# A change to a kernel

A Trainium2 kernel in raw Bass. Each change is traced through the code before it is run; then its result is given, and at the end why.

## The inputs

From the reference program:

~~~python
D_MODEL = 1024
BATCH = 1
SEQ = 512
DEPTH = 1
GRID_W = 64
CTX_LEN = 256
HEAD_DIM = 64
ATTN_Q_HEADS = 8
ATTN_KV_HEADS = 2
ATTN_GROUP = ATTN_Q_HEADS // ATTN_KV_HEADS
WINDOW = 128
ATTN_BLOCK = 128
ROPE_BASE = 10000.0
DN_HEADS = 8
DN_HEAD_DIM = 64
CONV_W = 3
CHUNK = 64
N_DIR = 2
D_FF = 4 * D_MODEL
EPS = 1e-6
NEG_INF = -1e30
ATTN_WIDTH = ATTN_Q_HEADS * HEAD_DIM
KV_WIDTH = ATTN_KV_HEADS * HEAD_DIM
DN_WIDTH = DN_HEADS * DN_HEAD_DIM
IN_SPLITS = (ATTN_WIDTH, KV_WIDTH, KV_WIDTH, DN_WIDTH, DN_WIDTH, DN_WIDTH, DN_WIDTH,
             N_DIR * DN_HEADS, N_DIR * DN_HEADS, D_MODEL, D_MODEL)
IN_WIDTH = 4 * DN_WIDTH + ATTN_WIDTH + 2 * KV_WIDTH + 2 * N_DIR * DN_HEADS + 2 * D_MODEL
DEPTH_2 = 2
POOL_WIDTH = 512
POOL_WINDOWS = (2, 4, 8, 16)
POOL_GROUPS = len(POOL_WINDOWS)
POOL_GC = POOL_WIDTH // POOL_GROUPS
N_HEADS = 4
V_DIM = 2 * HEAD_DIM
QK_WIDTH = N_HEADS * 2 * HEAD_DIM
ATTN_WIDTH_2 = N_HEADS * V_DIM
MIX_WIDTH = POOL_WIDTH + ATTN_WIDTH_2
def setup_inputs(seed=0):
    out = dict(first_inputs(seed))
    for name, value in second_inputs(seed + 1).items():
        if name != "x":
            out[name + "_2"] = value
    return out
def setup_inputs(seed=0):
    import zlib
    import numpy as np
    out = dict(_drawn_inputs(seed))
    spreads = {}
    factors = {'ctx': 3.89,
     'g_norm1': 2.672,
     'q_norm_g': 8.0,
     'k_norm_g': 8.0,
     'attn_sink': 8.0,
     'dn_norm_g': 5.29,
     'g_mix_2': 7.854,
     'g_mlp_2': 4.124,
     'lam_q2_2': 5.594,
     'g_subln_2': 22.165}
    for name, (base, spread) in spreads.items():
        noise = np.random.default_rng([zlib.crc32(name.encode()), seed]).standard_normal(out[name].shape)
        drawn = base * np.exp(spread * noise) if base else spread * noise
        out[name] = __import__('jax').numpy.asarray(drawn.astype(out[name].dtype))
    for name, factor in factors.items():
        out[name] = (out[name] * factor).astype(out[name].dtype)
    return out
~~~

## The kernel

This version passes the check below. Parts that the changes do not touch are left out, as marked.

~~~python
from contextlib import ExitStack
from itertools import cycle
import numpy as np
import concourse.bass as bass
from concourse import mybir
F32 = mybir.dt.float32
F32R = mybir.dt.float32r
BF16 = mybir.dt.bfloat16
ALU = mybir.AluOpType
ACT = mybir.ActivationFunctionType
AXX = mybir.AxisListType.X
P = 128
KT = 8
T = 512
TC = 256
# ... lines 16 to 32 left out
    at, out = 0, {}
# ... lines 34 to 37 left out
class Sig:
    def __init__(self, handle):
        self.handle, self.n, self.at, self.counting = handle, 0, {}, True
    def __call__(self, name=None, by=1):
        self.n += by
        self.at[name] = self.n
        return self.handle, by
    def also(self, name):
        self.at[name] = self.n
# ... lines 47 to 53 left out
class Banks:
    def __init__(self, views, by):
        self.views, self.by, self.at = views, by, {}
        self.restart()
    def restart(self):
        self.n, self.tenant, self.use = 0, [None] * 8, range(8)
    def take(self, name, among=None, width=1):
        among = list(among or self.use)
        b = among[self.n % len(among)]
        self.n += 1
        old = {self.tenant[x] for x in range(b, b + width)} - {None}
        for x in range(b, b + width):
            self.tenant[x] = name
        self.at[name] = b
        return [s[o] for o in sorted(old, key=str) for s in self.by if o in s.at]
# ... lines 69 to 73 left out
def build(nc, I, out):
    ctx = ExitStack()
    with ctx:
# ... lines 77 to 80 left out
        hi, lo = sig("piece_hi"), sig("piece_lo")
        acc = sig("tensor_done")
# ... lines 83 to 92 left out
        hh = sb("hh", [P, 2, KT, T], F32R)
# ... lines 94 to 100 left out
        rs = sb("rs", [P, T])
        sq = sb("sq", [P, 2, T])
        mi = sb("mi", [P, 16])
        REST = 18432
# ... lines 105 to 111 left out
        gg, yy = region([("gg", [P, 2, KT, T], F32R), ("yy", [P, 2, KT, T], F32R)])
        ar2, _, hc2, ctx2 = region([("ar2", [P, REST - 6144], F32), ("gap2", [P, 8], F32),
                                    ("hc2", [P, 2, KT, TC], F32R), ("ctx2", [P, KT, TC], F32)])
        g2, _, gc2 = region([("g2", [P, 2, KT, T], F32R), ("gapc", [P, 8], F32), ("gc2", [P, 2, KT, TC], F32R)])
        psum = [ctx.enter_context(nc.psum_tensor(f"ps{i}", [P, 1024], F32)) for i in range(4)]
        ps = Banks(psum, (act, dve))
# ... lines 118 to 125 left out
        def Q(name):
            a, w = po[name]
            return par1[:, a:a + w]
# ... lines 129 to 133 left out
        def pair(tile, k, sl=slice(None)):
            return tile[:, 0, k, sl], tile[:, 1, k, sl]
        def of(tile, at=0, sl=slice(None)):
            return lambda k: pair(tile, at + k, sl)
        def col(v, k):
            return v[:, k:k + 1]
# ... lines 140 to 156 left out
        def dense(name, src, kt=KT, cols=512, pk=KT, pc=128):
            s = comes(name, src, kt * cols)
            wv = raw[:, s, 0:kt * cols].rearrange("p (k c) -> p k c", k=kt)
            for k in range(0, kt, pk):
                for c in range(0, cols, pc):
                    pieces.append((name, s, wv[:, k:k + pk, c:c + pc], pk, pc))
# ... lines 163 to 175 left out
        for i in range(4):
            dense(f"w1{i}", I["w_1"][i])
# ... lines 178 to 181 left out
        dense("dz", I["w_1"][4])
        let_go("scr2")
        ada1 = hold("ada1")
        dense("mg0", I["w_mg"][0], cols=384)
        let_go("scr")
        for i in range(1, 8):
            dense(f"mg{i}", I["w_mg"][i], cols=384)
        for i in range(2):
            dense(f"out{i}", I["w_out"][i])
        let_go("ada1")
        def mlp_blocks(tag, w1, w2):
            for q in range(4):
                for n, w in (("u", w1), ("d", w2)):
                    for i in range(2):
                        dense(f"{tag}{n}{2 * q + i}", w[2 * q + i])
        tile_piece = {}
        def columns(name, slot, tiles_of):
            wv = raw[:, slot, :].rearrange("p (k c) -> p k c", k=KT)
            for c, tile in tiles_of:
                tile_piece[tile] = len(pieces)
# ... lines 202 to 212 stand in the diff
            c = comes(f"{tag}c", w[2], 4096)
            columns(f"{tag}c", c, [(0, (l, "q", 3)), (1, (l, "u", 2)), (2, (l, "u", 1)), (3, (l, "u", 0))])
        mlp_blocks("m0", I["w_mlp1"], I["w_mlp2"])
        slot2, soft2 = [None, None], [None, None]
        ada_slot = None
        for l in range(2):
            in_blocks(l, I[f"w_in2_{l}"])
            dense(f"o{l}0", I[f"w_out2_{l}"][0])
            let_go(f"att{l}")
            let_go(f"mix{l}")
            dense(f"o{l}1", I[f"w_out2_{l}"][1])
            if l == 0:
                ada_slot = hold("ada_slot")
            mlp_blocks(f"m{l + 1}", I[f"w_m1_{l}"], I[f"w_m2_{l}"])
            if l == 0:
                let_go("ada_slot")
        load_slot = {x[0]: x[1] for x in loads}
        load_before = {x[0]: x[4] for x in loads}
        first = {}
        for n, x in enumerate(pieces):
            first.setdefault(x[0], n)
        final = {x[0]: n for n, x in enumerate(pieces)}
        def w_of(n):
            _, _, _, pk, pc = pieces[n]
            return [ws[:, n % WSN, h, 0:pk * pc].rearrange("p (k c) -> p k c", k=pk) for h in range(2)]
        def sync_x(e, i):
            e.dma_start(xT[:, 4 * i:4 * i + 4, :], I["xT"][:, 4 * i:4 * i + 4, :]).then_inc(*come[f"x{i}"]("in", 16))
        def sync_loads(e):
            sync_x(e, 0)
            for name, k, src, w, before in loads:
# ... lines 243 to 246 left out
                if before in final:
                    e.wait_ge(*lo[final[before]])
                elif before is not None:
                    e.wait_ge(*(dve if before in ("ada1", "mix0", "mix1", "ada_slot") else acc)[before])
                if src is not None:
                    e.dma_start(raw[:, k, 0:w], src).then_inc(*raw_in[k](name, 16))
        done = {"hi": 0, "lo": 0}
        def split_hi(e, upto):
            while done["hi"] <= min(upto, len(pieces) - 1):
                n = done["hi"]
                done["hi"] += 1
                e.wait_ge(*raw_in[pieces[n][1]][pieces[n][0]])
                if n >= WSN:
                    e.wait_ge(*acc["used", n - WSN])
                e.activation(w_of(n)[0], pieces[n][2], ACT.Copy).then_inc(*hi(n))
        def split_lo(e, upto):
            while done["lo"] <= min(upto, len(pieces) - 1):
                n = done["lo"]
                done["lo"] += 1
                e.wait_ge(*hi[n])
                h, l = w_of(n)
                e.tensor_tensor(l, pieces[n][2], h.bitcast(F32), ALU.subtract).then_inc(*lo(n))
# ... lines 269 to 280 left out
        def pe_piece(e, n):
            e.wait_ge(*hi[n])
            e.wait_ge(*lo[n])
            h, l = w_of(n)
            return lambda k: (h[:, k, :], l[:, k, :])
        def pe_tile(e, n, groups, kt=KT, middle=None):
            lhs = pe_piece(e, n)
            for i, (name, rhs, w, ready) in enumerate(groups):
                for t in ps.take(name):
                    e.wait_ge(*t)
                product(e, ps[name][:, 0:w], lhs, rhs, kt, name, ready, middle if i == len(groups) - 1 else None)
            acc.also(("used", n))
        def pe_tiles(e, ns, names, rhs, w, order, ready):
            lhs = [pe_piece(e, n) for n in ns]
            for name in names:
                for t in ps.take(name):
                    e.wait_ge(*t)
            for i, k in order:
                e.wait_ge(*dve[ready, k])
                (lh, ll), (rh, rl) = lhs[i](k), rhs(k)
                o = ps[names[i]][:, 0:w]
                e.matmul(o, lh, rh, start=k == 0, stop=False)
                e.matmul(o, lh, rl, start=False, stop=False)
                m = e.matmul(o, ll, rh, start=False, stop=k == KT - 1)
                if k == KT - 1:
                    m.then_inc(*acc(names[i]))
        by_feature = [(i, k) for k in range(KT) for i in range(2)]
# ... lines 308 to 329 left out
        def dve_silu_c(e, tag, c, u, o, waits):
# ... lines 331 to 333 left out
            e.scalar_tensor_tensor(u, c, 0.0, u, ALU.min, ALU.subtract).then_inc(*dve((tag, "u2")))
# ... lines 335 to 388 left out
        def pe_stat(e, tag, n, bufs, among=None):
            for t in ps.take((tag, "st"), among):
                e.wait_ge(*t)
            e.wait_ge(*dve[tag, "sum", KT - 2])
            e.matmul(ps[tag, "st"][:, 0:n], ones[:, :], bufs[0], start=True, stop=False)
            e.wait_ge(*act[tag, "sq", KT - 1])
            e.matmul(ps[tag, "st"][:, 0:n], ones[:, :], bufs[1], start=False, stop=True).then_inc(*acc((tag, "st")))
        def act_root(e, name, o, src, scale):
            e.activation(o, src, ACT.Ln, scale=scale, bias=eps[0:o.shape[0], :]).then_inc(*act(name))
            e.wait_ge(*act.prev())
            e.activation(o, o, ACT.Exp, scale=-0.5).then_inc(*act((name, "root")))
        def act_rms(e, tag, n, o):
            e.wait_ge(*acc[tag, "st"])
            act_root(e, (tag, "st"), o, ps[tag, "st"][:, 0:n], 1.0 / 1024)
            act.also((tag, "rs"))
# ... lines 404 to 407 left out
        def act_norm(e, tag, bv, dst, bufs, ks=range(KT)):
            for k in ks:
                e.wait_ge(*dve[tag, "y", k])
                e.activation(dst[:, 0, k, :], bufs[k % 4], ACT.Identity, bias=bv(k)).then_inc(*act((tag, "hi", k)))
# ... lines 412 to 417 stand in the diff
            for k in range(KT + 2):
                yield
                if k < KT:
                    if k >= 4:
                        e.wait_ge(*dve[tag, k - 4])
                    e.scalar_tensor_tensor(bufs[k % 4], x[:, k, :], av(k), r, ALU.mult, ALU.mult).then_inc(
                        *dve((tag, "y", k)))
                if k >= 2:
                    e.wait_ge(*act[tag, "hi", k - 2])
                    e.scalar_tensor_tensor(dst[:, 1, k - 2, :], bufs[(k - 2) % 4], bv(k - 2),
                                           dst[:, 0, k - 2, :].bitcast(F32), ALU.add, ALU.subtract).then_inc(
                        *dve((tag, k - 2)))
        def act_head(e, name, dst, src, s, square, waits=()):
# ... lines 431 to 433 left out
            i = e.activation(dst, src, ACT.Copy)
# ... lines 435 to 438 left out
            e.activation(s, src, ACT.Square).then_inc(*act(name))
# ... lines 440 to 466 left out
        A1, A1c, A2, A2c = (mvec[:, 8 * i:8 * i + 8] for i in range(4))
# ... lines 468 to 553 left out
        def dve_first_gain(e, o, i, j):
            e.wait_ge(*dve["mod", i])
            e.scalar_tensor_tensor(o[:, 4 * i - 8:4 * i - 4], mod[:, 4 * i:4 * i + 4, j], 1.0,
                                   Q("gn1")[:, 4 * i - 8:4 * i - 4], ALU.add, ALU.mult).then_inc(*dve(("gain", i, j)))
        def vector_in(e):
            def y(k):
                if k >= 4:
                    e.wait_ge(*dve["x1", k - 4])
                e.scalar_tensor_tensor(bufs_x[k % 4], xT[:, k, :], gain1(k), rs[:, :], ALU.mult, ALU.mult).then_inc(
                    *dve(("x1", "y", k)))
            def low(k):
                e.wait_ge(*act["x1", "hi", k])
                e.scalar_tensor_tensor(hh[:, 1, k, :], bufs_x[k % 4], sh1(0)(k), hh[:, 0, k, :].bitcast(F32), ALU.add,
                                       ALU.subtract).then_inc(*dve(("x1", k)))
# ... lines 568 to 574 left out
            e.wait_ge(*act["x1", "rs"])
# ... lines 576 to 612 left out
        def pe_first_part(e, name, k):
            n, src, w, ready = first_tiles[name]
            if k == 0:
                e.wait_ge(*hi[n])
                e.wait_ge(*lo[n])
# ... lines 618 to 628 left out
        def pe_v_turn(e):
            for name, src, tiles, at in (("vt", "v", 4, 0), ("vtc", "vc", 2, 512)):
                e.wait_ge(*act[src])
# ... lines 632 to 687 left out
        def dve_conv(e, n, m, j, k, dst):
            w, src, c = Q("convw"), ps[n, m, k], dst.shape[1]
# ... lines 690 to 698 left out
        def scalar_qkv(e):
# ... lines 700 to 707 left out
            e.activation(ea, Q("alog")[0:32, :], ACT.Exp).then_inc(*act("ea"))
            for i, (name, x, n) in enumerate(ab_x):
                e.wait_ge(*acc[name])
                e.activation(x, ps[name][0:48, 0:n], ACT.Identity, bias=Q("dtb")[0:48, :]).then_inc(*act(name))
# ... lines 712 to 742 left out
        def vector_qkv(e):
# ... lines 744 to 746 left out
            e.tensor_scalar(qg8, Q("qg"), 0.125, None, ALU.mult).then_inc(*dve("qg8"))
            e.tensor_scalar(Q("convw"), Q("convw"), 0.5, None, ALU.mult).then_inc(*dve("convw"))
            e.wait_ge(*dve["convw"])
            for i, (name, x, n) in enumerate(ab_x):
                s = ab_s[i]
                e.wait_ge(*act[name, "sp"])
                e.scalar_tensor_tensor(x[32:48, :], x[32:48, :], 0.0, s[32:48, :], ALU.min, ALU.subtract).then_inc(
# ... lines 754 to 871 left out
        def pe_flow_part(e, f, k, banks):
            i, g = flows[f]
            n, m, _, _, dst = flow(f)
            if k == 0:
                if g == 0:
                    e.wait_ge(*hi[7 + i])
                    e.wait_ge(*lo[7 + i])
# ... lines 879 to 919 left out
        def act_attention_exp(e, j):
# ... lines 921 to 927 left out
            e.activation(es, Q("sink")[:, h:h + 1], ACT.Exp, bias=nm).then_inc(*act(("a1e", j)))
# ... lines 929 to 978 left out
        def dve_masks(e):
            e.wait_ge(*acc[load_before["att"]])
# ... lines 981 to 983 left out
            e.tensor_scalar(nsink, Q("sink"), -1.0, None, ALU.mult).then_inc(*dve("nsink"))
# ... lines 985 to 1050 left out
        def vector_gates(e):
            e.wait_ge(*acc["gate"])
            e.wait_ge(*dve[("q", 3), "end"])
            e.tensor_copy(rs[:, 0:192], ps_gate()).then_inc(*dve("gate"))
        def vector_decays(e):
# ... lines 1056 to 1058 left out
            e.tensor_tensor(flat(tail), ps_decay(96, 192), flat(Gc), ALU.subtract).then_inc(*dve("decay"))
# ... lines 1060 to 1074 left out
        def pe_tokens(e, i):
            src, srcc, _, n2 = turned[i]
# ... lines 1077 to 1354 left out
        def vector_delta(e):
# ... lines 1356 to 1359 left out
            e.wait_ge(*(lo[final[before]] if before in final else acc[before]))
# ... lines 1361 to 1371 left out
        def dve_step(e, s, step):
            A, V, Xt, IT = tA[s % 2], tV[s % 2], tXt[s % 3], tIT[s % 3]
            latent = s >= 4
            if step == "differences":
                e.wait_ge(*acc["g", s])
                e.tensor_tensor(sD, rowb(Gc, s), head8(("g", s)), ALU.subtract).then_inc(*dve(("g", s)))
# ... lines 1378 to 1381 left out
            elif step == "to queries" and latent:
                e.tensor_tensor(by_way(IT), masks("mincl"), by_way(sD), ALU.subtract).then_inc(*dve(("ITa", s)))
                dve.also(("differences", s))
            elif step == "A":
                e.wait_ge(*act["E", s])
                e.wait_ge(*acc["kk", s])
                kk = keys_by(("kk", s), 0) if latent else by_way(head8(("kk", s)))
                e.tensor_tensor(by_way(A), by_way(A), kk, ALU.mult).then_inc(*dve(("kk", s)))
                e.wait_ge(*dve.prev())
                e.tensor_tensor(A, A, rowb(bet, s), ALU.mult).then_inc(*dve(("A", s)))
            elif step == "qk" and latent:
                e.wait_ge(*act["IT", s])
                e.tensor_tensor(by_way(IT), by_way(IT), keys_by(("kk", s), 1), ALU.mult).then_inc(*dve(("qk", s)))
                dve.also(("kk", s))
            elif step == "first":
# ... lines 1397 to 1401 left out
                e.tensor_tensor(Xt, i64b, Xt, ALU.subtract).then_inc(*dve(("Xt", s, 0)))
# ... lines 1403 to 1406 left out
            elif step[0] == "z":
                l = int(step[1])
                e.wait_ge(*acc["z", s, l])
                e.tensor_tensor(by_parity(Xt), by_parity(Xt), wide8(("z", s, l)), ALU.subtract).then_inc(*dve(("z", s, l)))
                dve.also(("Xt", s, l))
            elif step == "ks":
# ... lines 1413 to 1421 left out
                e.tensor_tensor(sR, sVb, sR, ALU.subtract).then_inc(*dve(("R", s)))
# ... lines 1423 to 1466 left out
        def gpsimd_delta(e):
            before = load_before["scr"]
            e.wait_ge(*(lo[final[before]] if before in final else acc[before]))
# ... lines 1470 to 1506 left out
        def gpsimd_weights(e, t):
            if t > 1:
                e.wait_ge(*dve["modulated1", t - 2])
            e.dma_start(wada1[t % 2], I["w_ada1"][:, t, :]).then_inc(*wada_in[t % 2](("first", t), 16))
        def dve_modulate(e, t):
            e.wait_ge(*wada_in[t % 2]["first", t])
# ... lines 1513 to 1518 left out
        sz, yd = part(10240, 4, T), part(8192, 4, T)
        def tensor_merge(e):
# ... lines 1521 to 1523 left out
            for r in range(4):
                for t in ps.take(("yd", r)):
                    e.wait_ge(*t)
                e.wait_ge(*dve["of"])
# ... lines 1528 to 1531 left out
                m.then_inc(*acc(("yd", r)))
            acc.also("scr")
            ps.use = range(8)
            for mt in range(8):
                n = first[f"mg{mt}"]
                pe_tile(e, n, [(("ga", mt), of(hh), T, None)])
                pe_tile(e, n + 1, [(("gd", mt), of(hh), T, None)])
                pe_pair(e, n + 2, [(("ba", mt), 0, None if mt else "gga"), (("bd", mt), 4, None if mt else "ggd")])
        def pe_pair(e, n, groups):
            lhs = pe_piece(e, n)
            for name, h0, ready in groups:
                for t in ps.take(name):
                    e.wait_ge(*t)
                product(e, ps[name], lambda k: lhs(h0 + k), of(gg, h0), 4, name, ready)
            acc.also(("used", n))
        def scalar_merge(e):
            silu = act_silu_c(e, "silu_c1", cb1, junk1, [come["cb"]["c1"]])
            for _ in range(3):
                next(silu)
            meet(e, act, "delta")
            e.wait_ge(*dve["ssum"])
            act_root(e, "of", ssum, ssum, 1.0 / 64)
            next(silu, None)
            table(e, SET_SIGMOID)
            for m in range(4):
                split_hi(e, first["dz"] + m + 2)
                e.wait_ge(*acc["dz", m])
# ... lines 1559 to 1564 stand in the diff
                split_hi(e, first[f"mg{mt}"] + 4)
                if mt:
                    e.wait_ge(*dve["yy", mt - 1])
                e.wait_ge(*acc["ga", mt])
                e.activation(sq[:, 0, :], ps["ga", mt], ACT.Sigmoid).then_inc(*act(("ga", mt)))
# ... lines 1570 to 1574 left out
        def vector_merge(e):
# ... lines 1576 to 1580 left out
            next(silu)
            e.wait_ge(*act["of", "root"])
            e.tensor_tensor(of_o, of_o, ssum.rearrange("p (x o) -> p x o", o=1).to_broadcast([P, 32, 64]),
                            ALU.mult).then_inc(*dve("of"))
            next(silu, None)
            tiles = iter(range(32))
            for m in range(4):
                split_lo(e, first["dz"] + m + 2)
                e.wait_ge(*act["sz", m])
                e.tensor_tensor(sz[:, m, :], sz[:, m, :], ps["dz", m], ALU.mult).then_inc(*dve(("dz", m)))
# ... lines 1591 to 1604 stand in the diff
                split_lo(e, first[f"mg{mt}"] + 3)
                dve_modulate(e, next(tiles))
                split_lo(e, first[f"mg{mt}"] + 4)
                e.wait_ge(*act["ga", mt])
                e.wait_ge(*acc["ba", mt])
                e.tensor_tensor(sq[:, 0, :], sq[:, 0, :], ps["ba", mt], ALU.mult).then_inc(*dve(("ba", mt)))
                dve_modulate(e, next(tiles))
# ... lines 1612 to 1617 left out
                e.tensor_tensor(yy[:, 1, mt, :], sq[:, 0, :], yy[:, 0, mt, :].bitcast(F32), ALU.subtract).then_inc(
                    *dve(("yy", mt)))
                dve_modulate(e, next(tiles))
            e.wait_ge(*dve.prev())
            dve_gain(e, A2, mod, 4, 0, Q("gn2"))
            dve.also("ada1")
        SQX = [sq[:, i, :] for i in range(2)]
        SQC = [rs[:, 0:TC], rs[:, TC:T]]
# ... lines 1626 to 1629 left out
        def pe_row_stat(e, tag, row):
            j, _, _, _, w, bufs, bank = row
            pe_stat(e, (*tag, j), w, bufs, (bank,))
# ... lines 1633 to 1653 left out
        def modulation(l, at, n, at_weights, share):
# ... lines 1655 to 1673 left out
            def vector(e):
                silu = dve_silu_c(e, tag, cb, u, cb, [come["cb"][l]])
                todo = list(enumerate(jobs))
                for half in range(128):
                    if half in (7, 11):
                        next(silu, None)
                    n_ops = share(half // 2)[half % 2] if half >= 16 else 0
                    for i, (t, j) in todo[:n_ops]:
# ... lines 1682 to 1686 left out
                        if i == len(jobs) - 1:
                            dve.also(("mods", l))
                            if l:
                                dve.also("ada_slot")
# ... lines 1691 to 1695 left out
        def dve_gains2(e, l):
            md = mods[:, 1 + l, :, :]
            e.wait_ge(*dve["mods", l])
            dve_gain(e, A1, md, 1, 0, Q2("gmix", l))
            dve_gain(e, A1c, md, 1, 1, Q2("gmix", l))
            dve_gain(e, A2, md, 4, 0, Q2("gmlp", l))
# ... lines 1702 to 1707 stand in the diff
            by_size = rows_[::-1]
            def tensor(e, ready):
                beside = aside[3](e) if aside and len(aside) > 3 else iter(())
                for j, h, hid, x, w, bufs, bank in by_size:
                    n = start("u", 0)
                    pe_tiles(e, [n, n + 1], [(tag, "u", 0, m, j) for m in range(2)], of(h), w, by_feature, ready[j])
                for m in range(2):
                    acc.also(("used", start("u", 0) + m))
                for q in range(4):
                    for m in range(8):
                        next(beside, None)
                        if m + 8 * q < 2:
                            continue
                        pe_tile(e, start("u", q) + m, [((tag, "u", q, m, j), of(h), w, None)
                                                       for j, h, hid, x, w, bufs, bank in rows_])
                    for m in range(8):
                        next(beside, None)
                        end = q == 3 and m == 7
                        if end and final:
                            hid = rows_[0][2]
                            pe_tile(e, start("d", q) + m, [((tag, "d", q, m, t), of(hid, 0, TOKENS[t]), TC, None)
                                                           for t in range(2)], middle=lambda: pe_end_stat(e, 0))
                            pe_end_stat(e, 1)
                            return
                        pe_tile(e, start("d", q) + m,
                                [((tag, "d", q, m, j), of(hid), w, (tag, "hid", q, j) if m == 0 else None)
                                 for j, h, hid, x, w, bufs, bank in (by_size if end else rows_)],
# ... lines 1735 to 1741 stand in the diff
                for q in range(4):
                    for m in range(8):
                        split_hi(e, start("u", q) + m + 2)
                        for j, h, hid, x, w, bufs, bank in rows_:
                            r = sq[:, (m + j) % 2, 0:w]
                            e.wait_ge(*acc[tag, "u", q, m, j])
                            i = (8 * q + m) * len(rows_) + j
# ... lines 1749 to 1754 left out
                        next(beside, None)
                    for m in range(8):
                        split_hi(e, start("d", q) + m + 2)
                        if final and q == 3:
                            act_end(e, m, split=m == 7)
                        elif q == 3:
# ... lines 1761 to 1766 stand in the diff
                for q in range(4):
                    for m in range(8):
                        split_lo(e, start("u", q) + m + 2)
                        for row in rows_:
                            j, h, hid, x, w, bufs, bank = row
                            r = sq[:, (m + j) % 2, 0:w]
                            i = (8 * q + m) * len(rows_) + j
                            e.wait_ge(*act[tag, "u", q, m, j])
                            e.tensor_tensor(r, r, r, ALU.mult).then_inc(*dve((tag, "r2", i)))
                            if row is rows_[0]:
                                next(beside, None)
                            e.wait_ge(*act[tag, "hid", q, j, m])
                            e.tensor_tensor(hid[:, 1, m, :], r, hid[:, 0, m, :].bitcast(F32), ALU.subtract).then_inc(
                                *dve(((tag, "hid", q, j), m)))
                            dve.also((tag, "r", i))
                        next(beside, None)
                    for m in range(8):
                        split_lo(e, start("d", q) + m + 2)
                        next(beside, None)
                        if final and q == 3 and m == 7:
                            dve_end_residual(e)
                            return
                        for j, h, hid, x, w, bufs, bank in (by_size if q == 3 and m == 7 else rows_):
# ... lines 1790 to 1795 stand in the diff
            def pe_end_stat(e, t):
                for x in ps.take((tag, "st", t), (7,) if t == 0 else None):
                    e.wait_ge(*x)
                o, (total, square) = ps[tag, "st", t][:, 0:TC], SQX
# ... lines 1800 to 1803 left out
            def act_end(e, m, split):
                if not split:
                    e.wait_ge(*dve[tag, "d", 3, m, 0])
                    act_square(e, (tag, "s", 0), m, xT[:, m, :], SQX)
# ... lines 1808 to 1810 left out
                for t in range(2):
# ... lines 1812 to 1814 left out
                    e.activation(SQX[1][:, TOKENS[t]], xT[:, m, TOKENS[t]], ACT.Square).then_inc(*act((tag, "sq7", t)))
                    e.wait_ge(*acc[tag, "st", t])
                    act_root(e, (tag, "st", t), rs[:, TOKENS[t]], ps[tag, "st", t][:, 0:TC], 1.0 / 1024)
# ... lines 1818 to 1833 left out
        bufs_c2 = [ar2[:, 11264 + 256 * i:11520 + 256 * i] for i in range(4)]
        CS, CN = ("c2", "s"), ("c2", "n")
# ... lines 1836 to 1866 left out
        def vector_beside0(e):
            norm = dve_norm_steps(e, CN, ctx2, rs_c2, lambda k: col(A1c, k), shift_c2, hc2, bufs_c2, CS)
            for half, _ in enumerate(mod_l0[2](e)):
# ... lines 1870 to 1881 left out
                if n == 24:
                    e.wait_ge(*act["lam"])
                    e.tensor_tensor(nlam2, lam[:, :, 1:2], lam[:, :, 0:1], ALU.subtract).then_inc(*dve("nlam"))
# ... lines 1885 to 1894 left out
        def gpsimd_mlp0(e):
            e.wait_ge(*acc["out", 7])
            e.dma_start(ctx2[:, :, :], I["ctxT2"]).then_inc(*come["cx2"]("in", 16))
# ... lines 1898 to 1908 left out
        def second(l):
            last = l == 1
            md = mods[:, 1 + l, :, :]
            slot = slot2[l]
            rsc2 = ar2[:, 11008:11264]
# ... lines 1914 to 1926 left out
            xs, cs = (before, "s", 0), (before, "s", 1)
            tx, tc = (l, "nx"), (CN if l == 0 else (l, "nc"))
            shift = lambda j: lambda k: md[:, k, j:j + 1]
            both_streams = lambda name, m: [((l, name, m, j), of((hh, hc2)[j]), (T, TC)[j], None)
                                            for j in streams_of(name)]
            jobs = [(kind, qb, t4) for t4 in range(4) for kind in range(1 if last else 2) for qb in range(2 if kind else 4)]
# ... lines 1933 to 1936 left out
            streams_of = lambda name: range(2 if name == "k" or not last else 1)
            flows = [(name, m, j) for name, m in (("k", 2), ("q", 2), ("k", 3), ("q", 3), ("u", 2), ("u", 1), ("u", 0))
                     for j in streams_of(name)]
            out_rows = [(0, hh, None, xT, T, SQX, 7)] + ([] if last else [(1, hc2, None, ctx2, TC, SQC, 6)])
# ... lines 1941 to 1959 stand in the diff
                e.wait_ge(*acc[xs, "st"])
                e.dma_start(rope, I["rope2"]).then_inc(*come["rope"](l, 16))
                e.dma_start(wpl, I["w_pool"][l]).then_inc(*come["wpl"](l, 16))
            def rope_dst(name, m):
                return kall[:, m, 256:768] if name == "k" else q2[:, m, :]
            def ctx_dst(name, m):
                return kall[:, m, 0:256] if name == "k" else qc[:, m, :]
            ahead = [("k", 0), ("q", 0), ("k", 1), ("q", 1)]
            U = [3, 2, 1, 0]
            def pe_turn(e, name, m):
# ... lines 1970 to 2012 stand in the diff
                pe_tile(e, tile_piece[l, "q", 1], both_streams("q", 1))
                pe_turn(e, "k", 1)
            def pe_pool(e, m, j, bank=None):
                w = (T, TC)[j]
                e.wait_ge(*dve[l, "y", m, j])
                for t in ps.take((l, "wp", m, j), bank):
# ... lines 2019 to 2021 left out
            def act_keep(e, name, m, j):
                e.wait_ge(*acc[l, name, m, j])
                e.activation(ctx_dst(name, m) if j else rope_dst(name, m), ps[l, name, m, j][:, 0:(T, TC)[j]],
                             ACT.Identity, scale=0.125 if name == "q" else 1.0).then_inc(*act((l, name, m, j)))
            def act_up(e, m, j):
                w = (T, TC)[j]
                e.wait_ge(*acc[l, "u", m, j])
                e.wait_ge(*pool[l, "zero"])
# ... lines 2030 to 2051 stand in the diff
            def pool_up(m, j):
                return (mixp, mixpc)[j][:, m, :]
            def pool_two(j):
                if j:
                    return ar2[:, 11840:12128], soft[:, 3072:3360]
# ... lines 2057 to 2060 left out
            def gpsimd_in2(e):
                e.wait_ge(*lo[final[load_before[f"mix{l}"]]])
# ... lines 2063 to 2065 left out
            def dve_pool_sums(e, m, j):
                cur, L = pool_up(m, j), (T, TC)[j] + 32
                e.wait_ge(*act[l, "u", m, j])
                if m != U[0]:
                    e.wait_ge(*acc[l, "wp", U[U.index(m) - 1], j])
                elif j:
                    e.wait_ge(*lo[final[load_before[f"att{l}"]]])
                else:
                    e.wait_ge(*act[tc, "hi", KT - 1])
                for i in range(m + 1):
                    L -= 1 << i
                    if i:
                        e.wait_ge(*dve.prev())
                    two = pool_two(j)[i % 2]
                    e.tensor_tensor(two[:, 0:L], cur[:, 0:L], cur[:, 1 << i:(1 << i) + L], ALU.add).then_inc(
                        *dve((l, "sums", m, j)))
                    cur = two
            def dve_pool_mean(e, m, j):
                w, win, y = (T, TC)[j], 2 << m, pooled(m, j)
                ed = C("edge").rearrange("p (g e) -> p g e", g=4)
                e.wait_ge(*dve[l, "sums", m, j])
                e.tensor_scalar(y, y, 1.0 / win, None, ALU.mult).then_inc(*dve())
                e.wait_ge(*dve.prev())
                e.tensor_tensor(y[:, 0:8], y[:, 0:8], ed[:, m, 0:8], ALU.mult).then_inc(*dve())
                e.tensor_tensor(y[:, w - 8:w], y[:, w - 8:w], ed[:, m, 8:16], ALU.mult).then_inc(*dve())
                e.wait_ge(*dve.prev())
                e.tensor_tensor(y, y, pool_up(m, j)[:, 16:16 + w], ALU.subtract).then_inc(*dve((l, "y", m, j)))
# ... lines 2093 to 2097 left out
            def dve_turn_sin(e, name, m):
                e.wait_ge(*acc[(l, name, m, 0), "pm"])
                e.wait_ge(*dve.prev())
                e.tensor_tensor(rs[:, :], ps[(l, name, m, 0), "pm"], rope[:, 1, :], ALU.mult).then_inc(
                    *dve(((l, name, m, 0), "pm")))
            def dve_turn_cos(e, name, m):
                x = rope_dst(name, m)
                e.tensor_tensor(x, x, rope[:, 0, :], ALU.mult).then_inc(*dve())
# ... lines 2106 to 2123 stand in the diff
                dve_turn_sin(e, "k", 1)
                dve_turn_cos(e, "k", 1)
                split_lo(e, tile_piece[l, "q", 1] + 3)
            def cols_of(i):
                return TC if jobs[i][0] else 768
# ... lines 2129 to 2227 left out
            def pe_flow_part2(e, f, k):
                name, m, j = flows[f]
                n = tile_piece[l, name, m]
                if k == 0:
                    if j == 0:
                        e.wait_ge(*hi[n])
                        e.wait_ge(*lo[n])
# ... lines 2235 to 2268 left out
            def pe_out_tiles(e, order):
                n = first[f"o{l}0"]
                names = [(l, "out", m, 0) for m in range(2)]
                for i, k in order:
                    if k == OK[0]:
                        e.wait_ge(*hi[n + i])
                        e.wait_ge(*lo[n + i])
# ... lines 2276 to 2358 left out
            def mixed(m, j):
                src = head_out2(m - 4, j) if m >= 4 else pool_up(m, j)[:, 0:(T, TC)[j]]
                return (hc2 if j else hh), src
            def act_mix(e, m, j):
                dst, src = mixed(m, j)
# ... lines 2364 to 2366 left out
                e.activation(dst[:, 0, m, :], src, ACT.Copy).then_inc(*act((l, "mix", m, j)))
            def scalar_attention2(e):
                e.wait_ge(*lo[final[load_before[f"att{l}"]]])
# ... lines 2370 to 2422 left out
            def dve_mix(e, m, j):
                dst, src = mixed(m, j)
                e.wait_ge(*act[l, "mix", m, j])
                e.tensor_tensor(dst[:, 1, m, :], src, dst[:, 0, m, :].bitcast(F32), ALU.subtract).then_inc(
# ... lines 2427 to 2473 left out
            def vector_out2(e):
                split_lo(e, first[f"o{l}0"] + 1)
                meet(e, dve, (l, "attention"))
                for m in range(8):
                    split_lo(e, first[f"o{l}0"] + m + 2)
# ... lines 2479 to 2482 left out
            gains = lambda k: col(A2, k), lambda k: col(A2c, k)
            r_out = rs[:, :], rsc2
            def tensor_mlp(e):
                ps.use = range(8)
                up_down[0](e, [(l, "mx", 0), (l, "mx", 1)])
            def scalar_mlp(e):
                norm_c = lambda ks: act_norm(e, (l, "mx", 1), shift2(md, 1), hc2, bufs_m[1], ks)
                if not last:
                    act_rms(e, (l, "so", 1), TC, rsc2)
                    norm_c(range(0, 3))
                act_rms(e, (l, "so", 0), T, rs[:, :])
                if not last:
                    norm_c(range(3, KT))
                act_norm(e, (l, "mx", 0), shift2(md, 0), hh, bufs_m[0])
                up_down[1](e, (l, "mx", 0))
            def vector_mlp(e):
                for j, h, hid, x, w, bufs, bank in out_rows[::-1]:
                    dve_norm(e, (l, "mx", j), x, r_out[j], gains[j], shift2(md, j), h, bufs_m[j], (l, "so", j))
                up_down[2](e)
# ... lines 2502 to 2508 stand in the diff
                    [vector_head, vector_in2, vector_attention2, vector_out2, vector_mlp],
                    [gpsimd_head, gpsimd_in2, gpsimd_mlp])
        second_block = [second(0), second(1)]
        res = ar2[:, 8192:12288].rearrange("p (t k n) -> p t k n", t=2, k=KT)
        def vector_final(e):
            e.wait_ge(*act["m2", "gained", 6])
            for t in range(2):
                e.wait_ge(*act[("m2", "st", t), "root"])
                r = rs[:, TOKENS[t]]
# ... lines 2518 to 2524 left out
        def sync_out(e):
            for t in range(2):
                for k0, k1, last in ((0, 4, 0), (4, 8, 7)):
                    e.wait_ge(*dve["scaled", t, last])
# ... lines 2529 to 2637 left out
def kernel(**inputs):
# ... lines 2639 to 2654 left out
    aq, ak, av, dq, dk, dv, dz, da, db, ga, gd = (w[:, a:b] for a, b in zip(cut[:-1], cut[1:]))
# ... lines 2656 to 2668 left out
    def rows(v, at=0):
# ... lines 2670 to 2709 left out
~~~

## The check

Each version is built for the chip and then run in the instruction-level simulator with its race detector on. The run must end, and the outputs must be finite and agree with the reference within bounds. A version can fail by a data race, a semaphore race, a deadlock, NaN or inf, wrong values, a read of memory that it has not written, or a refusal by the build. The simulator fills memory that was never written with NaN and refuses most reads of bytes that still belong to an earlier tile.

## Change 1, to the kernel above

~~~diff
--- before.py
+++ after.py
@@ -202,11 +202,10 @@
                 pieces.append((name, slot, wv[:, :, c * 128:c * 128 + 128], KT, 128))
         def in_blocks(l, w):
             tag = f"in{l}"
+            dense(f"{tag}v", w[3], pk=2, pc=512)
             a = comes(f"{tag}a", w[0], 4096)
-            columns(f"{tag}a", a, [(0, (l, "u", 3)), (1, (l, "k", 0)), (2, (l, "q", 0))])
+            columns(f"{tag}a", a, [(0, (l, "u", 3)), (1, (l, "k", 0)), (2, (l, "q", 0)), (3, (l, "k", 1))])
             slot2[l] = hold(f"mix{l}")
-            dense(f"{tag}v", w[3], pk=2, pc=512)
-            columns(f"{tag}a", a, [(3, (l, "k", 1))])
             b = comes(f"{tag}b", w[1], 4096)
             columns(f"{tag}b", b, [(0, (l, "q", 1)), (1, (l, "k", 2)), (2, (l, "q", 2)), (3, (l, "k", 3))])
             soft2[l] = hold(f"att{l}")
@@ -412,6 +411,8 @@
         def dve_norm(e, *args):
             for _ in dve_norm_steps(e, *args):
                 pass
+        def dve_norm_steps_of(*args):
+            return [lambda e: dve_norm_steps(e, *args)]
         def dve_norm_steps(e, tag, x, r, av, bv, dst, bufs, stats=None):
             e.wait_ge(*act[stats or tag, "rs"])
             e.wait_ge(*dve.prev())
@@ -1559,6 +1560,8 @@
                 e.activation(sz[:, m, :], ps["dz", m], ACT.Sigmoid).then_inc(*act(("sz", m)))
                 e.activation(gg[:, 0, m, :], ya[:, m, :], ACT.Copy).then_inc(*act(("gga", m)))
             for r in range(4):
+                if r < 2:
+                    split_hi(e, first["mg0"] + 2 + r)
                 e.wait_ge(*dve["yd", r])
                 e.activation(gg[:, 0, 4 + r, :], yd[:, r, :], ACT.Copy).then_inc(*act(("ggd", r)))
             for mt in range(8):
@@ -1591,14 +1594,19 @@
                 e.wait_ge(*act["gga", m])
                 e.tensor_tensor(gg[:, 1, m, :], ya[:, m, :], gg[:, 0, m, :].bitcast(F32), ALU.subtract).then_inc(
                     *dve(("gga", m)))
-            for r in range(4):
-                e.wait_ge(*acc["yd", r])
-                e.wait_ge(*dve["dz", r])
-                e.scalar_tensor_tensor(yd[:, r, :], ps["yd", r], Q("dng"), sz[:, r, :], ALU.mult, ALU.mult).then_inc(
-                    *dve(("yd", r)))
-                e.wait_ge(*act["ggd", r])
-                e.tensor_tensor(gg[:, 1, 4 + r, :], yd[:, r, :], gg[:, 0, 4 + r, :].bitcast(F32),
-                                ALU.subtract).then_inc(*dve(("ggd", r)))
+            for r in range(5):
+                if r < 4:
+                    e.wait_ge(*acc["yd", r])
+                    e.wait_ge(*dve["dz", r])
+                    e.scalar_tensor_tensor(yd[:, r, :], ps["yd", r], Q("dng"), sz[:, r, :], ALU.mult,
+                                           ALU.mult).then_inc(*dve(("yd", r)))
+                if r:
+                    e.wait_ge(*act["ggd", r - 1])
+                    e.tensor_tensor(gg[:, 1, 3 + r, :], yd[:, r - 1, :], gg[:, 0, 3 + r, :].bitcast(F32),
+                                    ALU.subtract).then_inc(*dve(("ggd", r - 1)))
+                if r == 2:
+                    split_lo(e, first["mg0"] + 2)
+            split_lo(e, first["mg0"] + 3)
             for mt in range(8):
                 split_lo(e, first[f"mg{mt}"] + 2)
                 dve_modulate(e, next(tiles))
@@ -1702,6 +1710,7 @@
             if l == 0:
                 dve_gain(e, A2c, md, 4, 1, Q2("gmlp", l))
         TOKENS = (slice(0, TC), slice(TC, T))
+        begin_context = [None, None]
         def mlp_streams(tag, md, rows_, aside=None, final=False):
             def start(way, q):
                 return first[f"{tag}{way}{2 * q}"]
@@ -1735,7 +1744,6 @@
                                 middle=(lambda: pe_row_stat(e, (tag, "s"), rows_[1])) if end and len(rows_) > 1 else None)
                         if q == 2 and m == 7:
                             ps.use = range(8 - len(rows_))
-                pe_row_stat(e, (tag, "s"), rows_[0])
             def scalar(e, norm):
                 e.wait_ge(*dve[norm, KT - 1])
                 beside = aside[1](e) if aside else iter(())
@@ -1761,6 +1769,8 @@
                             for j, h, hid, x, w, bufs, bank in (by_size if m == 7 else rows_):
                                 e.wait_ge(*dve[tag, "d", q, m, j])
                                 act_square(e, (tag, "s", j), m, x[:, m, 0:w], bufs)
+                                if m == 7 and j:
+                                    begin_context[1][0](e)
                         next(beside, None)
             def vector(e):
                 beside = aside[2](e) if aside else iter(())
@@ -1790,6 +1800,8 @@
                             if q:
                                 e.wait_ge(*dve[tag, "d", q - 1, m, j])
                             dve_residual(e, (tag, "d", q, m, j), x, m, w, gate_col(md, 5, m, j))
+                            if q == 3 and m == 7 and j:
+                                begin_context[1][1](e)
                             if q == 3 and 0 < m < KT - 1:
                                 dve_square_sum(e, (tag, "s", j), m, bufs)
                         next(beside, None)
@@ -1941,19 +1953,27 @@
             bufs_m = mod_bufs(T, ar2[:, 9216:10240]), [ar2[:, 256 * i:256 * i + 256] for i in range(4)]
             rows_ = [(0, hh, g2, xT, T, SQX, 7)] + ([] if last else [(1, hc2, gc2, ctx2, TC, SQC, 6)])
             up_down = mlp_streams(f"m{l + 1}", md, rows_, None if last else mod_l1, last)
+            def act_begin_context(e):
+                act_rms(e, cs, TC, rsc2)
+                act_norm(e, tc, shift(1), hc2, bufs_c2, range(0, 3))
+            norm_context = dve_norm_steps_of(tc, ctx2, rsc2, lambda k: col(A1c, k), shift(1), hc2, bufs_c2, cs)
+            def dve_begin_context(e):
+                norm_context[1:] = [norm_context[0](e)]
+                for _ in range(5):
+                    next(norm_context[1])
+            if l:
+                begin_context[l] = act_begin_context, dve_begin_context
             def scalar_head(e):
-                split_hi(e, tile_piece[l, "u", 3] + 2)
-                if l:
-                    act_rms(e, cs, TC, rsc2)
-                    act_norm(e, tc, shift(1), hc2, bufs_c2, range(0, 3))
-                act_rms(e, xs, T, rs[:, :])
+                split_hi(e, first[f"in{l}v"] + 2)
                 if l:
                     act_norm(e, tc, shift(1), hc2, bufs_c2, range(3, KT))
+                act_rms(e, xs, T, rs[:, :])
                 act_norm(e, tx, shift(0), hh, bufs_x2)
             def vector_head(e):
-                split_lo(e, tile_piece[l, "u", 3] + 2)
+                split_lo(e, first[f"in{l}v"] + 2)
                 if l:
-                    dve_norm(e, tc, ctx2, rsc2, lambda k: col(A1c, k), shift(1), hc2, bufs_c2, cs)
+                    for _ in norm_context[1]:
+                        pass
                 dve_norm(e, tx, xT, rs[:, :], lambda k: col(A1, k), shift(0), hh, bufs_x2, xs)
             def gpsimd_head(e):
                 e.wait_ge(*dve["mods", l])
@@ -1970,43 +1990,43 @@
                 if (name, m) == ("k", 0):
                     e.wait_ge(*come["cst2"]["in"])
                 pe_head_turn(e, (l, name, m, 0), T, rope_dst(name, m), "perm2", act[l, name, m, 0])
+            def pe_values(e, kh, tokens):
+                h, lw = w_of(first[f"in{l}v"] + kh)
+                e.wait_ge(*hi[first[f"in{l}v"] + kh])
+                e.wait_ge(*lo[first[f"in{l}v"] + kh])
+                for i in tokens:
+                    if kh == 0:
+                        for t in ps.take((l, "v", i)):
+                            e.wait_ge(*t)
+                    src, at = (hc2, i * 128) if i < 2 else (hh, (i - 2) * 128)
+                    for k in (2 * kh, 2 * kh + 1):
+                        e.wait_ge(*dve[tc if i < 2 else tx, k])
+                        xh, xl = pair(src, k, slice(at, at + 128))
+                        for a, b in ((xh, h), (xh, lw), (xl, h)):
+                            mm = e.matmul(ps[l, "v", i], a, b[:, k % 2, :], start=k == 0 and a is xh and b is h,
+                                          stop=k == 7 and a is xl)
+                    if kh == 3:
+                        mm.then_inc(*acc((l, "v", i)))
+                if kh == 3:
+                    acc.also(("used", first[f"in{l}v"] + kh))
+                elif 5 in tokens:
+                    mm.then_inc(*acc(("used", first[f"in{l}v"] + kh)))
             def tensor_in2(e):
+                ps.use = range(6)
+                pe_values(e, 0, (0, 1))
+                pe_stat(e, xs, T, SQX, (7,))
+                pe_values(e, 1, (0, 1))
+                pe_values(e, 2, (0, 1))
+                for kh in range(3):
+                    pe_values(e, kh, range(2, 6))
+                pe_values(e, 3, range(6))
                 ps.use = range(8)
-                n = tile_piece[l, "u", 3]
-                cn = [(i, (l, name, m, 1)) for i, (name, m) in enumerate((("u", 3), ("k", 0), ("q", 0)))
-                      if name == "k" or not last]
-                pe_tiles(e, [n + i for i, _ in cn], [name for _, name in cn], of(hc2), TC,
-                         [(i, k) for k in range(KT) for i in range(len(cn))], tc)
-                pe_tiles(e, [n, n + 1], [(l, "u", 3, 0), (l, "k", 0, 0)], of(hh), T, by_feature, tx)
-                for i in range(2):
-                    acc.also(("used", n + i))
-                pe_tiles(e, [n + 2], [(l, "q", 0, 0)], of(hh), T, [(0, k) for k in range(KT)], tx)
-                acc.also(("used", n + 2))
+                pe_tile(e, tile_piece[l, "u", 3], both_streams("u", 3))
+                pe_tile(e, tile_piece[l, "k", 0], both_streams("k", 0))
+                pe_tile(e, tile_piece[l, "q", 0], both_streams("q", 0))
                 pe_turn(e, "k", 0)
-                n = first[f"in{l}v"]
-                for kh in range(4):
-                    h, lw = w_of(n + kh)
-                    e.wait_ge(*hi[n + kh])
-                    e.wait_ge(*lo[n + kh])
-                    for i in range(6):
-                        if kh == 0:
-                            for t in ps.take((l, "v", i)):
-                                e.wait_ge(*t)
-                        src, at = (hc2, i * 128) if i < 2 else (hh, (i - 2) * 128)
-                        for kk in range(2):
-                            k = 2 * kh + kk
-                            xh, xl = pair(src, k, slice(at, at + 128))
-                            for a, b in ((xh, h), (xh, lw), (xl, h)):
-                                mm = e.matmul(ps[l, "v", i], a, b[:, kk, :], start=k == 0 and a is xh and b is h,
-                                              stop=k == 7 and a is xl)
-                        if kh == 3:
-                            mm.then_inc(*acc((l, "v", i)))
-                    if kh < 3:
-                        mm.then_inc(*acc(("used", n + kh)))
-                    else:
-                        acc.also(("used", n + kh))
+                pe_tile(e, tile_piece[l, "k", 1], both_streams("k", 1))
                 pe_turn(e, "q", 0)
-                pe_tile(e, tile_piece[l, "k", 1], both_streams("k", 1))
                 e.wait_ge(*come["wpl"][l])
                 for j in streams_of("u"):
                     pe_pool(e, 3, j)
@@ -2030,22 +2050,15 @@
                 e.activation(pool_up(m, j)[:, 16:16 + w], ps[l, "u", m, j][:, 0:w], ACT.Copy).then_inc(
                     *act((l, "u", m, j)))
             def scalar_in2(e):
-                n = tile_piece[l, "u", 3]
-                if not last:
-                    act_up(e, 3, 1)
-                act_keep(e, "k", 0, 1)
-                if not last:
-                    act_keep(e, "q", 0, 1)
-                act_up(e, 3, 0)
-                act_keep(e, "k", 0, 0)
-                split_hi(e, n + 4)
-                act_keep(e, "q", 0, 0)
-                split_hi(e, n + 7)
+                split_hi(e, tile_piece[l, "k", 0])
                 for i in range(6):
                     e.wait_ge(*acc[l, "v", i])
                     e.activation(vall[:, i, :], ps[l, "v", i], ACT.Copy).then_inc(*act((l, "v", i)))
-                for name, m in ahead[2:]:
-                    split_hi(e, tile_piece[l, name, m] + 2)
+                split_hi(e, tile_piece[l, "q", 0])
+                for j in streams_of("u"):
+                    act_up(e, 3, j)
+                for name, m in ahead:
+                    split_hi(e, tile_piece[l, name, m] + (2 if (name, m) != ("q", 0) else 1))
                     for j in streams_of(name):
                         act_keep(e, name, m, j)
                 split_hi(e, tile_piece[l, "q", 1] + 3)
@@ -2106,18 +2119,17 @@
                 e.wait_ge(*dve.prev())
                 e.tensor_tensor(x, x, rs[:, :], ALU.add).then_inc(*dve(((l, name, m, 0), "end")))
             def vector_in2(e):
-                n = tile_piece[l, "u", 3]
-                split_lo(e, n + 4)
+                split_lo(e, tile_piece[l, "q", 0])
+                for j in streams_of("u"):
+                    dve_pool_sums(e, 3, j)
+                    dve_pool_mean(e, 3, j)
+                    split_lo(e, tile_piece[l, "q", 0] + 1)
                 e.wait_ge(*come["rope"][l])
                 dve_turn_sin(e, "k", 0)
                 dve_turn_cos(e, "k", 0)
-                split_lo(e, n + 7)
+                split_lo(e, tile_piece[l, "k", 1] + 1)
                 dve_turn_sin(e, "q", 0)
                 dve_turn_cos(e, "q", 0)
-                for j in streams_of("u"):
-                    dve_pool_sums(e, 3, j)
-                    dve_pool_mean(e, 3, j)
-                split_lo(e, tile_piece[l, "k", 1] + 2)
                 for j in streams_of("u"):
                     dve_pool_out(e, 3, j)
                 split_lo(e, tile_piece[l, "q", 1] + 2)
@@ -2502,7 +2514,7 @@
             def gpsimd_mlp(e):
                 meet(e, pool, (l, "attention"))
                 if l == 0:
-                    e.wait_ge(*acc[load_before["ada_slot"]])
+                    e.wait_ge(*dve[load_before["ada_slot"]])
                     mod_l1[0](e)
             return ([tensor_in2, tensor_attention2, tensor_out2, tensor_mlp],
                     [scalar_head, scalar_in2, scalar_attention2, scalar_out2, scalar_mlp],
~~~

### Trace

1. The hunks in order.
 - `in_blocks`: `in{l}v` is loaded and cut first. Piece order becomes v0..v3, u3, k0, q0, k1. With B = `first["in{l}v"]`, these are B..B+7. Raw slots of `mix`/`att` shift.
 - `dve_norm_steps_of`: a new one-element list holding a generator maker.
 - `scalar_merge`/`vector_merge`: splits of mg0+2 and mg0+3 move among the `yd` steps, and the DVE `ggd` subtract trails by one.
 - `begin_context` and `mlp_streams`: row 0's statistic leaves the end of `tensor`. After row 1's last residual and square, ACT and DVE start the next context norm (`rsc2`, `bufs_c2`, `hc2`).
 - `second`: `act_begin_context` and `dve_begin_context`. The heads finish the remaining steps and split to B+2.
 - `tensor_in2`: `ps.use = range(6)`, `pe_values` by halves, `pe_stat(e, xs, T, SQX, (7,))` in between, then u3, k0, q0, k1.
 - `scalar_in2`, `vector_in2`: reordered to match.
 - `gpsimd_mlp`: waits on `dve` instead of `acc` for `ada_slot`.

2. Loads. Does `dve_pool_sums(3, 1)` wait for a piece that the DVE has not yet split? It waits on `lo[final[load_before["att{l}"]]]`. Slot choice is in left-out lines. If `att` follows `in{l}a`, `final` is k1 = B+7. The loop in `vector_in2` runs j=0, then `split_lo(e, tile_piece[l, "q", 0] + 1)`, which is B+7, before j=1. That line closes the question for this slot choice. `sync_loads` already takes `mix0` from `dve` and other held names from `acc`, so the `gpsimd_mlp` edit is consistent with `ada_slot` now following `mix0`; the slot itself cannot be read off.

3. Merge. The `dz` loop reaches m=3 and splits dz+5 = mg0+1. ACT then splits mg0+2 at r=0 and mg0+3 at r=1. DVE at r=1 does yd1, then waits `act["ggd", 0]`, issued by ACT at r=0. At r=2 it waits ggd1, then `split_lo(mg0+2)`, whose hi was issued earlier. At r=4 only the trailing subtract runs, on index 3+4=7 with `yd[:, 3]`. Indices 4..7 are all covered. The split of mg0+3 waits for `("used", mg0+3-WSN)`; WSN is left out. If it is 3, that is ga0's tile, which needs lo of mg0 (already split) and a bank. DVE can reach yd2 without ACT's r=1, so only a ga0 bank held by yd3 would stick. The printed lines show no such clash.

4. Early context norm. It is called where `j` is nonzero at q=3, m=7, so only where a context row exists. For tag m1, DVE does residual (3,7,1), then five `next`s. The first waits `act[cs, "rs"]`. ACT reaches `act_rms` after its square of row 1, and needs PE's `pe_row_stat(rows_[1])` in the `middle` of row 0's last tile. That needs `sum` 6 (DVE, at m=6) and `sq` 7 (ACT, just issued). No cycle appears. The `next`s then give y0, y1, y2 with low0, y3 with low1. ACT's three `hi` steps need y0..y2 only. `hc2`'s last readers are the q=3 "u" tiles, whose `acc` ACT has already waited on. When `A1c` for l=1 is written is in left-out lines, so that point stays open.

5. PE head, l=0. The first call is `pe_values(e, 0, (0, 1))`. It waits on hi/lo of B and on `dve[tc, 0]` and `dve[tc, 1]`. For l=0 `tc` is CN, computed beside the earlier MLP. For l=1 low0 and low1 come from step 4. Then `pe_stat` with `xs` reads SQX, written by the earlier MLP's residual squares. Its name equals the old `(tag, "s", 0)`, so `act_rms(e, xs, ...)` finds it. That part closes.

6. Which banks do the six value tiles get? `take` does `b = among[self.n % len(among)]` and then `self.n += 1` on every call, whatever `among` is. Let n be the counter on entry, with `ps.use = range(6)`.
 - v0: n mod 6.
 - v1: (n+1) mod 6.
 - `pe_stat(..., (7,))`: bank 7, but the counter still moves to n+3.
 - v2: (n+3) mod 6; v3: (n+4) mod 6; v4: (n+5) mod 6.
 - v5: (n+6) mod 6 = n mod 6.
 So v5 takes v0's bank for every n, and bank (n+2) mod 6 is skipped. The old code took v0..v5 in six consecutive calls from `range(8)`, so all were distinct.

7. What does that take return? `old = {self.tenant[x] ...}` holds `(l, "v", 0)`, and the method returns `s[o]` for each of `(act, dve)` with `o in s.at`. ACT names that increment in `scalar_in2`: `e.activation(vall[:, i, :], ps[l, "v", i], ACT.Copy).then_inc(*act((l, "v", i)))`. Thus, if the name is registered at emission, PE waits for ACT's copy of v0 before v5's first matmul.
 Is it registered? PE waits on DVE and ACT names while those engines wait on `acc` names, in both directions, and `Sig` has a `counting` flag. This points to a counting pass whose names are known when the waits are emitted; the body that proves it is left out.

8. Can that copy run? ACT does `e.wait_ge(*acc[l, "v", i])` for i=0. The increment is made only under `if kh == 3: mm.then_inc(*acc((l, "v", i)))`, in `pe_values(e, 3, range(6))`. PE issues that after `for kh in range(3): pe_values(e, kh, range(2, 6))`, and the blocked wait is in the kh=0 trip of that loop, at i=5. PE waits for ACT's copy of v0, ACT waits for PE's final matmul of v0, and that matmul is behind the blocked wait on the same queue. Nothing else increments either name. The cycle closes at l=0 already.
 Were the wait absent, v5's `start` matmul would clear and overwrite v0's open sums, since the Trainium skill's page on PSUM says a `first_mm` clears the bits of the whole bank on the quadrants written. That version would give wrong values with no error.

9. Remaining places. ACT's splits to k0 = B+5 precede the v copies and depend on used v pieces 0 to 2 at most if the ring has three buffers; those are marked on the last token, `elif 5 in tokens`, so they too sit behind the blocked wait. Later, DVE's `split_lo(q0)` waits on a hi that ACT issues after the v copies; PE's v3 needs only lo B+3, which precedes it in DVE's order. `pe_tile` u3, k0, q0 and the turn of k0 are in an order that ACT's keeps follow. Nothing there fails earlier.

10. Weighing. The bank collision follows from printed lines for every starting counter, on every schedule. The result is a wait by PE on its own later work, met in the first `tensor_in2`. Open points (slots, `WSN`, when `A1c` is ready) are either later or unproved. The forecast is a deadlock at v5's bank take; wrong values are the lesser alternative if the wait were not emitted.

Verdict before the run: it deadlocks (chance of passing: 4 in 100).

### Result

The version deadlocked.

~~~text
DeadlockException: Deadlock detected!
simulate(): machine quiescent with 10 timeline(s) still parked — deadlock:
  Core 0: PE waits for ACT, ACT waits for PE.
  Core 0: PE is stuck at I-9104 (EventSemaphore, just before kernel.py:2006): scalar_done (Sem103) is 518 and must be >= 519. ACT I-24055 (Activation, kernel.py:2056) would add 1, but comes 5 instructions after I-24047, where ACT is stuck; 609 more instructions would add to it.
  Core 0: ACT is stuck at I-24047 (Activation, kernel.py:260): tensor_done (Sem102) is 516 and must be >= 517. PE I-9111 (Matmult, kernel.py:2006) would add 1, but comes 6 instructions after I-9104, where PE is stuck; 513 more instructions would add to it.
  Core 0: PL is stuck at I-26425 (EventSemaphore, just before kernel.py:1671): tensor_done (Sem102) is 516 and must be >= 685. PE I-9111 (Matmult, kernel.py:2006) would add 1, but comes 6 instructions after I-9104, where PE is stuck; 513 more instructions would add to it.
  Core 0: DVE is stuck at I-20129 (TensorTensor, kernel.py:267): piece_hi (Sem100) is 122 and must be >= 123. ACT I-24047 (Activation, kernel.py:260) would add 1, but ACT is stuck at it; 172 more instructions wo
~~~

## Trying a fix

Steps 6 to 8 found it: PE at I-9104, six before I-9111, the last matmul of v5's first turn, waits for v0's copy (519). ACT stops earlier than step 8 says, at line 260, needing 517 from I-9111. The repair must give the six open sums distinct banks.

~~~diff
--- before.py
+++ after.py
@@ -1997,5 +1997,5 @@
                 for i in tokens:
                     if kh == 0:
-                        for t in ps.take((l, "v", i)):
+                        for t in ps.take((l, "v", i), (i,)):
                             e.wait_ge(*t)
                     src, at = (hc2, i * 128) if i < 2 else (hh, (i - 2) * 128)
~~~

Value tile i now gets bank i, and the statistic keeps bank 7, so no value tile evicts another. The first waits are for residuals of the preceding MLP, which DVE finishes without value sums. The counter still advances by seven, so later banks rotate as before. The risk is a second fault behind this one, most likely the early context norm for l=1, whose gain A1c is written in left-out lines. A pass is more likely than not. Chance of passing: 77 in 100.

The patched version passed the check.

The pass confirms that distinct banks remove the mutual wait, and that no second fault showed behind it in the simulator; it was not run on a chip. The forecast for the patch says that `A1c` is written in left-out lines. In fact `dve_gains2` shows the `dve_gain` call that writes it; where `dve_gains2` is called is what is left out. The patch cures the fault and keeps the new order of the change. It gives up the rotation of the value tiles, so one may take a recently used bank. In `tensor_in2`, `ps.use = range(6)` now selects nothing, because each take before `range(8)` names its bank.

## Why change 1 failed

The rule is in `take`: `self.n += 1` runs whatever `among` is, so a call that names its own bank still uses up a place in the rotation. Before the change, no other take stood between the six value takes, and eight banks were in use.

A chip would hang too: these are semaphore waits in the program, and the Trainium skill's page on debugging hangs lists unsatisfiable waits as a cause (not run).

The trace in hindsight. Step 6 decided it: the statistic advances the shared counter.

Step 8 is false about where ACT stands: "ACT waits for PE's final matmul of v0". The run has ACT inside `split_hi`, before the copy of v0. The wait named in step 8 would also close a cycle, but it was never reached. Step 8 is also wrong that without the eviction wait there would be "no error": on a chip, v5's matmuls of the `kh == 3` turn would write the shared bank after `acc[l, "v", 0]` had released ACT's copy of v0, with nothing to order the two, which is a data race as well as wrong values. Step 9 did say that the splits sit behind the blocked wait.

Step 2 is false in saying that `sync_loads` takes "`mix0` from `dve` and other held names from `acc`": its line takes `ada1`, `mix0`, `mix1` and `ada_slot` from `dve`. The forecast did not rest on it.

Step 7's guess at a counting pass is settled to this extent: the wait was emitted. Slots, `WSN` and the time of `A1c` rested on left-out lines. The pass of the patched version clears them in the simulator.

To carry over. When tiles held open together draw banks from a rotating counter, replay every call that advances it, including calls with an explicit bank. If two open tiles share a bank, check whether the eviction wait needs work queued behind it.
